# Start-up of layer 0: input tokens moved to another SBUF region, first normalised operand and first projection done in two token halves, row sums of squares shared between two engines, row-scale transpose moved behind the second projection

A Trainium2 kernel in raw Bass, reviewed for correctness before it was run.

## The reference

~~~python
import math
import jax, jax.numpy as jnp
from jax import lax
import numpy as np
D_MODEL = 1024
BATCH = 1
SEQ = 1024
DEPTH = 2
MEM_LEN = 256
A_HEADS = 8
A_HEAD_DIM = 64
IDX_HEADS = 4
IDX_DIM = 64
TOPK_MAX = 256
B_HEADS = 4
B_QK_DIM = 64
B_V_DIM = 2 * B_QK_DIM
MIX_WIDTH = A_HEADS * A_HEAD_DIM + B_HEADS * B_V_DIM
MEM_HEADS = 4
MEM_HEAD_DIM = D_MODEL // MEM_HEADS
D_FF = 2816
CONV_WIDTH = 3
ROPE_THETA = 500000.0
ROPE_FRACTION = 4
Q_BLOCK = 128
EPS = 1e-6
SPLITS = (A_HEADS * A_HEAD_DIM, A_HEAD_DIM, A_HEAD_DIM,
          IDX_HEADS * IDX_DIM, IDX_DIM, IDX_HEADS,
          2 * B_HEADS * B_QK_DIM, 2 * B_HEADS * B_QK_DIM, B_HEADS * B_V_DIM)
IN_WIDTH = sum(SPLITS)
kernel_name = 'hybrid_dsa_diffattn_convglu_trunk'
def _rms_norm(x, g):
    xf = x.astype(jnp.float32)
    y = xf * lax.rsqrt(jnp.mean(xf * xf, axis=-1, keepdims=True) + EPS)
    return (y * g.astype(jnp.float32)).astype(x.dtype)
def _rope_tables(positions, rot_dim):
    inv_freq = ROPE_THETA ** (-jnp.arange(0, rot_dim, 2, dtype=jnp.float32) / rot_dim)
    ang = positions.astype(jnp.float32)[..., None] * inv_freq
    return jnp.cos(ang), jnp.sin(ang)
def _partial_rope(t, cos, sin):
    rot = t.shape[-1] // ROPE_FRACTION
    half = rot // 2
    tr = t[..., :rot].astype(jnp.float32)
    t1, t2 = tr[..., :half], tr[..., half:]
    c = cos[:, :, None, :]
    s = sin[:, :, None, :]
    rotated = jnp.concatenate([t1 * c - t2 * s, t2 * c + t1 * s], axis=-1).astype(t.dtype)
    return jnp.concatenate([rotated, t[..., rot:]], axis=-1)
def _to_blocks(t):
    b, s = t.shape[:2]
    return t.reshape((b, s // Q_BLOCK, Q_BLOCK) + t.shape[2:]).swapaxes(0, 1)
def _from_blocks(t):
    nb, b, qb = t.shape[:3]
    return t.swapaxes(0, 1).reshape((b, nb * qb) + t.shape[3:])
def _dsa_attention(q_a, k_a, v_a, q_idx, k_idx, w_idx):
    seq = q_a.shape[1]
    n_sel = min(TOPK_MAX, seq // 4)
    key_pos = jnp.arange(seq)
    q_pos = key_pos.reshape(seq // Q_BLOCK, Q_BLOCK)
    def block(args):
        qa_b, qi_b, wi_b, qp = args
        causal = key_pos[None, :] <= qp[:, None]
        dots = jnp.einsum('bqhd,bkd->bqhk', qi_b, k_idx,
                          preferred_element_type=jnp.float32) * IDX_DIM ** -0.5
        score = jnp.einsum('bqhk,bqh->bqk', jax.nn.relu(dots),
                           wi_b.astype(jnp.float32)) * IDX_HEADS ** -0.5
        score = jnp.where(causal[None], score, -jnp.inf)
        _, sel = lax.top_k(score, n_sel)
        k_sel = jax.vmap(lambda t, i: t[i])(k_a, sel)
        v_sel = jax.vmap(lambda t, i: t[i])(v_a, sel)
        valid = sel <= qp[None, :, None]
        logits = jnp.einsum('bqhd,bqkd->bqhk', qa_b, k_sel,
                            preferred_element_type=jnp.float32) * A_HEAD_DIM ** -0.5
        logits = jnp.where(valid[:, :, None, :], logits, -jnp.inf)
        p = jax.nn.softmax(logits, axis=-1)
        return jnp.einsum('bqhk,bqkd->bqhd', p.astype(v_sel.dtype), v_sel)
    out = lax.map(block, (_to_blocks(q_a), _to_blocks(q_idx), _to_blocks(w_idx), q_pos))
    return _from_blocks(out)
def _diff_attention(q_b, k_b, v_b, lam):
    seq = q_b.shape[1]
    key_pos = jnp.arange(seq)
    q_pos = key_pos.reshape(seq // Q_BLOCK, Q_BLOCK)
    def block(args):
        qb_blk, qp = args
        causal = key_pos[None, :] <= qp[:, None]
        logits = jnp.einsum('bqhcd,bkhcd->bhcqk', qb_blk, k_b,
                            preferred_element_type=jnp.float32) * B_QK_DIM ** -0.5
        logits = jnp.where(causal, logits, -jnp.inf)
        p = jax.nn.softmax(logits, axis=-1)
        a = p[:, :, 0] - lam * p[:, :, 1]
        return jnp.einsum('bhqk,bkhe->bqhe', a.astype(v_b.dtype), v_b)
    return _from_blocks(lax.map(block, (_to_blocks(q_b), q_pos)))
def _memory_attention(xn, memn, w_q, w_kv, w_o):
    b, s, _ = xn.shape
    m = memn.shape[1]
    q = (xn @ w_q).reshape(b, s, MEM_HEADS, MEM_HEAD_DIM)
    k, v = jnp.split(memn @ w_kv, 2, axis=-1)
    k = k.reshape(b, m, MEM_HEADS, MEM_HEAD_DIM)
    v = v.reshape(b, m, MEM_HEADS, MEM_HEAD_DIM)
    logits = jnp.einsum('bqhd,bkhd->bhqk', q, k,
                        preferred_element_type=jnp.float32) * MEM_HEAD_DIM ** -0.5
    p = jax.nn.softmax(logits, axis=-1)
    o = jnp.einsum('bhqk,bkhd->bqhd', p.astype(v.dtype), v).reshape(b, s, D_MODEL)
    return o @ w_o
def _conv_glu(xn, w_gate_up, conv_w, conv_b, w_down):
    g, u = jnp.split(xn @ w_gate_up, 2, axis=-1)
    g = lax.conv_general_dilated(
        g, conv_w[:, None, :].astype(g.dtype), window_strides=(1,),
        padding=[(CONV_WIDTH - 1, 0)], dimension_numbers=('NWC', 'WIO', 'NWC'),
        feature_group_count=D_FF) + conv_b
    return (jax.nn.silu(g) * u) @ w_down
def setup_inputs(seed: int = 0) -> dict:
    key = jax.random.key(seed)
    ks = jax.random.split(key, 24)
    f32 = jnp.float32
    def nrm(k, shape, scale):
        return jax.random.normal(k, shape, f32) * scale
    def gain(k, shape):
        return 1.0 + 0.02 * jax.random.normal(k, shape, f32)
    offset = jax.random.randint(ks[2], (BATCH, 1), 0, 1024, dtype=jnp.int32)
    positions = offset + jnp.arange(SEQ, dtype=jnp.int32)[None, :]
    return {
        'x': nrm(ks[0], (BATCH, SEQ, D_MODEL), 1.0),
        'mem': nrm(ks[1], (BATCH, MEM_LEN, D_MODEL), 1.0),
        'positions': positions,
        'mix_norm_g': gain(ks[3], (DEPTH, D_MODEL)),
        'w_in': nrm(ks[4], (DEPTH, D_MODEL, IN_WIDTH), D_MODEL ** -0.5),
        'lambda_q1': nrm(ks[5], (DEPTH, B_QK_DIM), 0.1),
        'lambda_k1': nrm(ks[6], (DEPTH, B_QK_DIM), 0.1),
        'lambda_q2': nrm(ks[7], (DEPTH, B_QK_DIM), 0.1),
        'lambda_k2': nrm(ks[8], (DEPTH, B_QK_DIM), 0.1),
        'diff_norm_g': gain(ks[9], (DEPTH, B_V_DIM)),
        'w_out': nrm(ks[10], (DEPTH, MIX_WIDTH, D_MODEL), MIX_WIDTH ** -0.5),
        'mem_attn_norm_g': gain(ks[11], (DEPTH, D_MODEL)),
        'mem_norm_g': gain(ks[12], (DEPTH, D_MODEL)),
        'w_q_mem': nrm(ks[13], (DEPTH, D_MODEL, D_MODEL), D_MODEL ** -0.5),
        'w_kv_mem': nrm(ks[14], (DEPTH, D_MODEL, 2 * D_MODEL), D_MODEL ** -0.5),
        'w_o_mem': nrm(ks[15], (DEPTH, D_MODEL, D_MODEL), D_MODEL ** -0.5),
        'ffn_norm_g': gain(ks[16], (DEPTH, D_MODEL)),
        'w_gate_up': nrm(ks[17], (DEPTH, D_MODEL, 2 * D_FF), D_MODEL ** -0.5),
        'conv_w': nrm(ks[18], (DEPTH, CONV_WIDTH, D_FF), CONV_WIDTH ** -0.5),
        'conv_b': nrm(ks[19], (DEPTH, D_FF), 0.02),
        'w_down': nrm(ks[20], (DEPTH, D_FF, D_MODEL), D_FF ** -0.5),
        'final_norm_g': gain(ks[21], (D_MODEL,)),
    }
def reference(x, mem, positions, mix_norm_g, w_in, lambda_q1, lambda_k1, lambda_q2,
              lambda_k2, diff_norm_g, w_out, mem_attn_norm_g, mem_norm_g, w_q_mem,
              w_kv_mem, w_o_mem, ffn_norm_g, w_gate_up, conv_w, conv_b, w_down,
              final_norm_g):
    b, s, _ = x.shape
    split_points = [int(v) for v in np.cumsum(SPLITS)[:-1]]
    cos, sin = _rope_tables(positions, A_HEAD_DIM // ROPE_FRACTION)
    h = x
    for l in range(DEPTH):
        xn = _rms_norm(h, mix_norm_g[l])
        proj = xn @ w_in[l]
        q_a, k_a, v_a, q_i, k_i, w_i, q_b, k_b, v_b = jnp.split(proj, split_points, axis=-1)
        q_a = _partial_rope(q_a.reshape(b, s, A_HEADS, A_HEAD_DIM), cos, sin)
        k_a = _partial_rope(k_a.reshape(b, s, 1, A_HEAD_DIM), cos, sin)[:, :, 0]
        q_i = _partial_rope(q_i.reshape(b, s, IDX_HEADS, IDX_DIM), cos, sin)
        k_i = _partial_rope(k_i.reshape(b, s, 1, IDX_DIM), cos, sin)[:, :, 0]
        q_b = _partial_rope(q_b.reshape(b, s, 2 * B_HEADS, B_QK_DIM), cos, sin)
        q_b = q_b.reshape(b, s, B_HEADS, 2, B_QK_DIM)
        k_b = _partial_rope(k_b.reshape(b, s, 2 * B_HEADS, B_QK_DIM), cos, sin)
        k_b = k_b.reshape(b, s, B_HEADS, 2, B_QK_DIM)
        v_b = v_b.reshape(b, s, B_HEADS, B_V_DIM)
        out_a = _dsa_attention(q_a, k_a, v_a, q_i, k_i, w_i)
        lam_init = 0.8 - 0.6 * math.exp(-0.3 * l)
        lam = (jnp.exp(jnp.sum(lambda_q1[l].astype(jnp.float32) * lambda_k1[l].astype(jnp.float32)))
               - jnp.exp(jnp.sum(lambda_q2[l].astype(jnp.float32) * lambda_k2[l].astype(jnp.float32)))
               + lam_init)
        out_b = _diff_attention(q_b, k_b, v_b, lam)
        out_b = _rms_norm(out_b, diff_norm_g[l]) * (1.0 - lam_init)
        mixed = jnp.concatenate([out_a.reshape(b, s, -1), out_b.reshape(b, s, -1)], axis=-1)
        h = h + mixed @ w_out[l]
        h = h + _memory_attention(_rms_norm(h, mem_attn_norm_g[l]), _rms_norm(mem, mem_norm_g[l]),
                                  w_q_mem[l], w_kv_mem[l], w_o_mem[l])
        h = h + _conv_glu(_rms_norm(h, ffn_norm_g[l]), w_gate_up[l], conv_w[l], conv_b[l], w_down[l])
    return _rms_norm(h, final_norm_g)
_drawn_inputs = setup_inputs
def setup_inputs(seed=0):
    import zlib
    import numpy as np
    out = dict(_drawn_inputs(seed))
    spreads = {}
    factors = {'diff_norm_g': 3.555,
     'mem_attn_norm_g': 8.0,
     'mem_norm_g': 8.0,
     'ffn_norm_g': 3.036,
     'conv_b': 4.238,
     'final_norm_g': 2.742}
    for name, (base, spread) in spreads.items():
        noise = np.random.default_rng([zlib.crc32(name.encode()), seed]).standard_normal(out[name].shape)
        drawn = base * np.exp(spread * noise) if base else spread * noise
        out[name] = __import__('jax').numpy.asarray(drawn.astype(out[name].dtype))
    for name, factor in factors.items():
        out[name] = (out[name] * factor).astype(out[name].dtype)
    return out
~~~

## The kernel before

This version passed the check below.

Parts that the change does not touch are left out, as marked.

~~~python
from contextlib import ExitStack
import math
import numpy as np
import concourse.bass as bass
from concourse import mybir
DEPTH, T, D, MEM, F = 2, 1024, 1024, 256, 2816
P = 128
KC = D // P
NB = T // P
HALF = 512
A_HEADS, DH, I_HEADS, B_HEADS = 8, 64, 4, 4
TOPK = 256
EPS = 1e-6
NEG = -1.0e30
DN = 8
FG = [22 - 2 * DN]
NF = F // P
SEL = [qb for qb in range(NB) if (qb + 1) * P > TOPK]
SO = [P * qb * (qb + 1) // 2 for qb in range(NB)]
SC_W = P * NB * (NB + 1) // 2
HALF_ROT, REST = 8, 48
W_RA, W_RB, W_IQ, W_VA, W_KA = 14 * HALF_ROT, 16 * HALF_ROT, 5 * REST, DH + I_HEADS + REST, DH + I_HEADS
R_RA1, R_RA2, R_IQ = 0, W_RA, 2 * W_RA
R_VA = R_IQ + W_IQ
R_KB = R_VA + W_VA
R_RB1 = R_KB + 8 * REST
R_RB2 = R_RB1 + W_RB
R_QB = R_RB2 + W_RB
R_QA = R_QB + 8 * REST
C_VB = R_QA + 8 * REST
IN_W = C_VB + B_HEADS * P
G_MIX, G_MQ, G_MK, G_FF, G_DIFF = 0, 8, 16, 24, 32
G_CB, G_CW, G_LAM = 33, 33 + NF, 33 + 4 * NF
G_W = G_LAM + 4 * DH
# ... lines 35 to 46 left out
UNITS = weight_units()
U = len(UNITS)
U_AT = {(k, i): n for n, (k, i, _, _) in enumerate(UNITS)}
F0 = [2 * DN]
OM, DOWN = U_AT["om", 0], U_AT["down", (0, 0)]
PRODUCTS = [("B22", "a"), ("B11", "b"), ("X3", "a"), ("X4", "b"), ("X1", "c"), ("X6", "a"), ("X7", "b")]
NPR = len(PRODUCTS)
NQ = NPR * (NF - 1)
ND = NPR * DN
NW = NQ + ND
DN_SUMS = 2 * DN
DN_PRODUCTS = [("B22",), ("B11",), ("B12", "B22", -1), ("B21", "B11", -1), ("B11", "B12", 0), ("B21", "B22", 0), ("B11", "B22", 1)]
DN_ADDS = [[(0, 0, -1), (1, 1, 1)], [(0, 0, 1), (1, 1, -1)], [(0, 1, 1)], [(1, 0, 1)], [(1, 1, -1)], [(0, 0, -1)], [(0, 0, 1), (1, 1, -1)]]
DN_FIRST = (0, 1, NPR - 1)
SUMS = [0, 1, 4, 5, 6]
BLOCKS_AT = {m: [("X6", m)] for m in range(4)}
BLOCKS_AT.update({m: [("X4", m - 4), ("X3", m - 4)] for m in range(4, 7)})
BLOCKS_THEN = [[("X4", 3), ("X3", 3)], [("X1", k) for k in range(4)], [("X7", k) for k in range(4)]]
BLOCKS = sum((BLOCKS_AT[m] for m in range(7)), []) + sum(BLOCKS_THEN, [])
NBL = len(BLOCKS)
N_EARLY = sum(len(BLOCKS_AT[m]) for m in range(7))
# ... lines 68 to 72 left out
RAW_FIRST = [b for b in BLOCKS if b[0] in ("X1", "X3", "X4")]
SUM_FIRST = [b for b in BLOCKS if b[0][0] == "X"]
CHUNK_AT = [4, 5, 0, 1, 2, 3]
CHUNK_STEP = {4 * DN: [0, 1], 5 * DN + 6: [2, 3], 6 * DN + 4: [4, 5]}
# ... lines 77 to 81 left out
N_PROJ = U_AT["qa", 2] + 1
FIRST_ROW = {"ra": R_RA1, "iq": R_IQ, "va": R_VA, "kb": R_KB, "rb": R_RB1, "qb": R_QB, "qa": R_QA}
TILES = [n for n in range(N_PROJ) if UNITS[n][0] != "vb"]
TILE_ROW = {}
for _n in TILES:
    TILE_ROW[_n] = FIRST_ROW[UNITS[_n][0]] + sum(UNITS[_m][3] for _m in TILES if _m < _n and UNITS[_m][0] == UNITS[_n][0])
FROM_PSUM = ("qb", "qa")
# ... lines 89 to 92 left out
TILES_OF = {m: [r for r, n in enumerate(TILES) if section(n) == m] for m in range(N_PROJ + 1)}
VW_AFTER = U_AT["kb", 0]
MEM_AFTER = U_AT["iq", 1]
I_BLOCKS = {U_AT["kb", 0]: [7, 6], U_AT["kb", 1]: [5, 4], U_AT["kb", 2]: [3, 2]}
I_LAST = U_AT["kb", 2]
ROUNDS = {n: 2 for n in range(I_LAST + 2, N_PROJ)}
# ... lines 99 to 101 left out
STEPS = [(h, NB - 1 - i if h % 2 else i) for h in range(B_HEADS) for i in range(NB)]
STEP_AT = {step: u for u, step in enumerate(STEPS)}
POOL_SPLITS = range(U_AT["qb", 0], N_PROJ + 1)
B_STEPS = [u for u, (_, qb) in enumerate(STEPS) if qb < NB // 2][:32 - sum(ROUNDS.values())]
B_LATE = 3
KV_JOBS = 4 * KC
KV_B = {2: [0, 1], 3: [2, 3], 12: [4], 13: [5], 14: [6], 15: [7], 16: [8], 17: [9], 18: [10], 19: [11], 28: [12], 29: [13], 30: [14], 31: [15]}
KV_A = {1: [16, 17, 18], 2: [19, 20, 21], 8: [22, 23], 10: [24, 25], 12: [26, 27], 16: [28, 29, 30, 31]}
assert sorted(sum(KV_B.values(), []) + sum(KV_A.values(), [])) == list(range(KV_JOBS))
KV_SLOT = (N_PROJ + 1) % 2
# ... lines 112 to 125 left out
    return [(qb, g) for qb in reversed(range(NB)) for g in range(2)]
def layer_jobs(l):
    j = []
    for n in range(N_PROJ):
        kind, i, _, _ = UNITS[n]
        if kind != "vb":
            j.append(("unit", n))
        elif i[1] == 0:
            j += [("VB", i[0], 0), ("VB", i[0], 1)]
        if n == 0:
            j += [("ssq", 0), ("ssqc", 0)] if l else [("RT",)]
        j += [("TVW",)] * (n == VW_AFTER)
        j += [("TM0", 0), ("TM0", 1)] * (l == 0 and n == MEM_AFTER)
        j += [("I", qb, h) for qb in I_BLOCKS.get(n, []) for h in range(I_HEADS)]
    j += b_events()[:-B_LATE] + a_events()
    j += [("unit", U_AT["out", m]) for m in range(KC)]
    for kind, i in MEMORY:
        if kind == "qm":
            j.append(("unit", U_AT["qm", i]))
        else:
# ... lines 146 to 153 left out
OUT_ORDER = [5, 6, 7, 4, 0, 1, 2, 3]
MEMORY = [("qm", 0), ("ssqc", 1), ("qm", 1), ("qm", 2), ("SM", 0), ("qm", 3), ("qm", 4), ("SM", 1), ("qm", 5), ("qm", 6), ("qm", 7)]
# ... lines 156 to 179 left out
JOBS = [(0, "X", tb) for tb in range(NB)] + [(l, *job) for l in range(DEPTH) for job in layer_jobs(l)]
JOBS += [(DEPTH - 1, "Y", 0), (DEPTH - 1, "ssqc", 3)] + [(DEPTH - 1, "Y", tb) for tb in range(1, NB)]
J = {name: n for n, name in enumerate(JOBS)}
assert len(J) == len(JOBS)
SETS = 4
N_POOL = 3
FIRST_SEL = (B_HEADS - 1) * NB + 4
assert FIRST_SEL > B_STEPS[-1] + 1
BY_VEC, BY_ACT = SEL[:3], SEL[3:]
TAB_STEPS = 12
REFUSED = 16384.0
NORMS = 3
def program(nc, x, mem, pos, cols, gfin, w_in, w_out, w_q, w_kv, w_o, w_gu, w_dn, ident_in, vecs_in, cmask_in, h_spill, qk_spill, v_spill, cs_spill, act_spill, xm_spill, kv_spill, rows_sum, cols_sum, out):
    f32, f32r, i32, i16, u16, u8, i8 = (mybir.dt.float32, mybir.dt.float32r, mybir.dt.int32, mybir.dt.int16, mybir.dt.uint16, mybir.dt.uint8, mybir.dt.int8)
    ALU, ACT, AX = mybir.AluOpType, mybir.ActivationFunctionType, mybir.AxisListType
    ctx = ExitStack()
    with ctx:
        base = (nc.sbuf_base + 63) // 64 * 64
        def at(name, shape, dt, off):
            return nc.alloc_sbuf_tensor_at(name, shape, dt, offset=base + off)
        KB = 1024
        XH, XL, RING, TAB, HB, AB = 0, 32 * KB, 64 * KB, 88 * KB, 96 * KB, 128 * KB
        AB_W = 18496
        CONST = AB + AB_W * 4
        xs_hi = at("xs_hi", [P, KC, T], f32r, XH)
        xs_lo = at("xs_lo", [P, KC, T], f32r, XL)
        pt_a = at("pt_a", [P, 2, NB, HALF], f32, XH)
        p_a = at("p_a", [P, 2, 4, T], f32, XL)
        tok_in = at("tok_in", [P, NB, D], f32, XH)
        y_fin = at("y_fin", [P, KC, T], f32, XH)
        tok_out = at("tok_out", [P, NB, D], f32, XL)
        raw = [at(f"raw{s}", [P, KC * P], f32, RING + 4 * KB * s) for s in range(2)]
        w_hi = [at(f"w_hi{s}", [P, KC * P], f32r, RING + 8 * KB + 4 * KB * s) for s in range(2)]
        w_lo = [at(f"w_lo{s}", [P, KC * P], f32r, RING + 16 * KB + 4 * KB * s) for s in range(2)]
        cos_t = at("cos_t", [P, T], f32, TAB)
        sin_t = at("sin_t", [P, T], f32, TAB + 4 * KB)
        h_t = at("h_t", [P, KC, T], f32, HB)
        mixed = at("mixed", [P, KC, T], f32, HB)
# ... lines 218 to 291 left out
        w_sum = [at(f"w_sum{k}", [P, HALF], f32, TAB + 2 * KB * k) for k in range(2)]
        ang = ab("ang", [P, T], start=0)
        turns_i = ab("turns_i", [P, T], i32)
        turns = ab("turns", [P, T])
        pos_i = ab("pos_i", [P, T], i32)
        ident_f, cmask_f = ab("ident_f", [P, P]), ab("cmask_f", [P, P])
        neg_ang = ab("neg_ang", [P, T])
        lam_vec = ab("lam_vec", [P, DEPTH, 4 * DH])
        lam_j = ab("lam_j", [P, 2, DH])
        sq_tok = ab("sq_tok", [P, T])
        coff = [CONST]
        def cst(name, shape, dt=f32):
            t = at(name, shape, dt, coff[0])
            coff[0] += (int(np.prod(shape[1:])) * (1 if dt == u8 else 4) + 31) // 32 * 32
            return t
        ident_r, cmask_r = cst("ident_r", [P, P], f32r), cst("cmask_r", [P, P], f32r)
        ident, cmask = ident_r[:, :].bitcast(f32), cmask_r[:, :].bitcast(f32)
        ones = cst("ones", [P, P])
        vecs = cst("vecs", [P, 1])
# ... lines 311 to 343 left out
        ps = [ctx.enter_context(nc.psum_tensor(f"ps{s}", [P, T], f32)) for s in range(SETS)]
        sems = {}
        def sem(name):
            sems[name] = ctx.enter_context(nc.semaphore(name))
# ... lines 348 to 360 left out
             "mem_dma", "dve_step", "src_done", "idx_done",
             "exb_done", "xm_done", "kvhi_done", "kvlo_done", "qmhi_done", "pthi_done", "rcolm_ready", "sum_pool", "xm_out", "ab_ready", "rca_ready", "rstd_ready", "exa_done", "pa_pool", "pa_dve", "root_done", "lam_step", "ms_done",
             "memn_done", "out_read", "nbm_ready", "pm_ready", "gate_c", "conv_done", "silu_done",
             "ahi_done", "alo_done", "rsm_done", "sum_done", "phi_done", "plo_done", "product_done", "first_kept", "second_read", "c12_read", "c21_read", "gate_done", "ga_done", "xraw_done", "xsum_done", "up_read", "qhi_done", "qlo_done", "vb_read", "v_out", "idx_dma", "idx_rest",
             "qa_dma", "probe_done", "count_done", "low_done", "thr_done", "halves_go", "cs_out", "cs_in", "rcol_step", "rcol_ready", "xs_read", "scaled"))
        stack_dma = [sem(f"stack_dma{k}") for k in range(2)]
        v_dma = [sem(f"v_dma{k}") for k in range(2)]
        qa_last = sem("qa_last")
        xm_dma = sem("xm_dma")
        tok_sums = sem("tok_sums")
        mask_ready = sem("mask_ready")
        step_done, dsum_done, dhi_done, dlo_done, ddiff_done = (
            sem(n) for n in ("step_done", "dsum_done", "dhi_done", "dlo_done", "ddiff_done"))
        pre_copy, pre_sum = sem("pre_copy"), sem("pre_sum")
        dw_dma = [sem(f"dw_dma{k}") for k in range(4)]
        d2_dma = [sem(f"d2_dma{k}") for k in range(4)]
        quad_dma = {b: [sem(f"quad_{b}_{k}") for k in range(2)] for b in ("B22", "B11", "B12", "B21")}
        fr_dma = [sem(f"fr_dma{k}") for k in range(2)]
        kv_out = [sem(f"kv_out{k}") for k in range(2)]
# ... lines 380 to 386 left out
        NR = len(TILES)
# ... lines 388 to 405 left out
        X_MIX, X_OUT, X_QM, X_FF = 0, KC, 2 * KC, 3 * KC
# ... lines 407 to 415 left out
        def wait_full(eng, job, l=None):
            eng.wait_ge(full[J[name(job, l)] % SETS], J[name(job, l)] // SETS + 1)
        def wait_drained(eng, job, l=None):
            eng.wait_ge(drained[J[name(job, l)] % SETS], J[name(job, l)] // SETS + 1)
        def wait_unit(eng, g):
            l, n = divmod(g, U)
# ... lines 422 to 864 left out
        def _(act):
            now["layer"] = 0
            A = nc.scalar.activation
            def split_hi(n):
# ... lines 869 to 879 left out
                for ks in parts(g % U):
                    w = slice(ks[0] * c, (ks[-1] + 1) * c)
                    A(w_hi[s][:, w], raw[s][:, w], ACT.Copy).then_inc(hi_done, 1)
            def square(N, k):
                before = sums_before(0, N)
                if k >= 1 and 7 * before + k - 2 > 0:
                    act.wait_ge(acc_done, 7 * before + max(k - 2, 0))
                if k == 0 and before:
                    act.wait_ge(acc_done, 7 * before)
                    wait_full(act, ("ssqc" if N % NORMS == 2 else "ssq", (N - 1) % NORMS), (N - 1) // NORMS)
                A(acc[:, :] if k == 0 else sq[:, k % 2, :], h_t[:, k, :], ACT.Square).then_inc(sq_done, 1)
            def gained(l, at, k):
                A(xs_hi[:, k, :], h_t[:, k, :], ACT.Copy, scale=packs[:, l, at + k:at + k + 1]).then_inc(xhi_done, 1)
            def root(i):
                job = ("ssq", i)
# ... lines 895 to 898 left out
            def root_columns(i):
                job, r = ("ssqc", i), now["layer"] + i // NORMS
                wait_full(act, job)
                A(rcol_l[:, :], bank(job)[:, 0:NB], ACT.Ln, scale=1.0 / D, bias=eps[:, 0:1]).then_inc(drained_of(job), 1)
                wait_drained(act, job)
                if i == 1:
                    A(rcol_m[:, :], rcol_l[:, :], ACT.Exp, scale=-0.5).then_inc(rcolm_ready, 1)
                    return
                A(rcol[:, :], rcol_l[:, :], ACT.Exp, scale=-0.5).then_inc(rcol_ready, 1)
                act.wait_ge(rcol_ready, r + 1)
            def roots_in():
                rows, cols = ("ssq", 0), ("ssqc", 0)
                wait_full(act, rows)
                A(rstd_in[:, :], bank(rows)[:, :], ACT.Ln, scale=1.0 / D, bias=eps[:, 0:1]).then_inc(drained_of(rows), 1)
                wait_full(act, cols)
                A(rcol_l[:, :], bank(cols)[:, 0:NB], ACT.Ln, scale=1.0 / D, bias=eps[:, 0:1]).then_inc(drained_of(cols), 1)
                wait_drained(act, rows)
                A(rstd_in[:, :], rstd_in[:, :], ACT.Exp, scale=-0.5).then_inc(rstd_ready, 1)
                wait_drained(act, cols)
                A(rcol[:, :], rcol_l[:, :], ACT.Exp, scale=-0.5).then_inc(rcol_ready, 1)
                act.wait_ge(rcol_ready, now["layer"] + 1)
            def rows_in():
                job = ("RT",)
                wait_full(act, job)
                A(rstd_in[:, :], bank(job)[:, :], ACT.Copy).then_inc(drained_of(job), 1)
                wait_drained(act, job)
                act.sem_inc(rstd_ready, 1)
                act.wait_ge(rcol_ready, 1)
                act.wait_ge(tab_step, TAB_STEPS)
                A(cs_raw[:, 1, :], ang[:, :], ACT.Sin).then_inc(tab_step, 1)
                A(cs_raw[:, 0, :], turns[:, :], ACT.Sin).then_inc(tab_step, 1)
            def evacuate_t(h, qb):
                job, u = ("T", h, qb), STEP_AT[h, qb]
                c = u % 4
                wait_full(act, job)
                if u > 3:
                    wait_full(act, ("V", *STEPS[u - 4]))
                A(pt_b[:, 0:qb + 1, c * P:(c + 1) * P], bank(job)[:, 0:(qb + 1) * P].rearrange("p (k q) -> p k q", q=P),
                  ACT.Copy).then_inc(drained_of(job), 1)
            def evacuate_v(h, qb):
                job = ("V", h, qb)
# ... lines 940 to 943 left out
                A(out_b[:, h, qb, :], src, ACT.Copy, scale=rcb[:, u, 0:1])
                A(sq_junk[:, u % 4, :], src, ACT.Square, scale=rcb[:, u, 0:1], accum_out=ssb[:, at_col:at_col + 1]).then_inc(drained_of(job), 1)
            rounds = [0]
            def count_above():
# ... lines 948 to 951 left out
                for b, qb in enumerate(BY_ACT):
                    w = (qb + 1) * P
                    A(signs[:, a:a + w], keys(nv + b), ACT.Sign, scale=-1.0, bias=probe[:, nv + b:nv + b + 1],
                      accum_out=below[:, nv + b:nv + b + 1]).then_inc(count_done, 1)
                    a += w
                if r == 16:
                    lower_halves()
            def lower_halves():
                act.wait_ge(halves_go, now["layer"] + 1)
                act.wait_ge(cs_out, 16)
                for b, qb in reversed(list(enumerate(SEL))):
                    w = (qb + 1) * P
                    half = score[:, SO[qb]:SO[qb] + w].bitcast(u16).rearrange("p (n h) -> p n h", h=2)[:, :, 0]
                    A(low_keys(b), half, ACT.Identity, scale=low_scale[:, b:b + 1], bias=low_bias[:, b:b + 1]).then_inc(low_done, 1)
            act.dma_start(ident_f[:, :], ident_in).then_inc(ident_dma, 16)
            act.dma_start(vecs[:, :], vecs_in).then_inc(pos_dma, 16)
            act.dma_start(pos_i[:, :], pos).then_inc(pos_dma, 16)
            act.dma_start(packs[:, :, :], cols[:, :, 0:G_LAM].rearrange("l p c -> p l c")).then_inc(pack_dma, 16)
            act.dma_start(cmask_f[:, :], cmask_in).then_inc(const_dma, 16)
            act.dma_start(gf[:, :], gfin).then_inc(const_dma, 16)
            for tb in range(NB):
                job = ("X", tb)
                wait_full(act, job)
                A(h_t[:, :, tb * P:(tb + 1) * P], bank(job)[:, :].rearrange("p (k t) -> p k t", t=P), ACT.Copy).then_inc(drained_of(job), 1)
                if tb == 1:
                    act.dma_start(lam_vec[:, :, :], cols[:, :, G_LAM:G_W].rearrange("l p c -> p l c")).then_inc(const_dma, 16)
                if tb == NB - 3:
                    split_hi(0)
            for tb in range(NB - SETS, NB):
                wait_drained(act, ("X", tb))
            act.wait_ge(pack_dma, 16)
            act.wait_ge(tok_sums, NB)
            for k in range(KC):
                gained(0, G_MIX, k)
            A(rcol_l[:, :], rcol_l[:, :], ACT.Ln, scale=1.0 / D, bias=eps[:, 0:1]).then_inc(rcol_step, 1)
            act.wait_ge(rcol_step, 1)
            A(rcol[:, :], rcol_l[:, :], ACT.Exp, scale=-0.5).then_inc(rcol_ready, 1)
            for l in range(DEPTH):
                now["layer"] = l
                pack = packs[:, l, :]
                rounds[0] = 0
                split_hi(1)
                if l:
                    roots_in()
                else:
                    rows_in()
                if l == 0:
                    act.wait_ge(lam_step, 2 * DEPTH)
                    A(lam_e[:, :], lam_s[:, :], ACT.Exp).then_inc(lam_step, 1)
                    act.wait_ge(tab_step, TAB_STEPS + 2)
                    act.dma_start(cs_spill[:, :, :], cs_raw[:, :, :]).then_inc(cs_out, 16)
                    act.dma_start(mem_tok[:, :, :], mem[0, :, :].rearrange("(b p) d -> p b d", p=P)).then_inc(mem_dma, 16)
                def memory_scales():
                    act.wait_ge(mem_dma, 16)
                    for b in range(2):
                        A(xm_st[0][:, b, :], mem_tok[:, b, :], ACT.Square, accum_out=ssm[:, b:b + 1]).then_inc(ms_done, 1)
                    act.wait_ge(ms_done, 2)
                    A(sdm[:, :], ssm[:, :], ACT.Ln, scale=1.0 / D, bias=eps[:, 0:1]).then_inc(ms_done, 1)
                    act.wait_ge(ms_done, 3)
                    A(rsm[:, :], sdm[:, :], ACT.Exp, scale=-0.5).then_inc(ms_done, 1)
                def high_part(r):
# ... lines 1013 to 1021 left out
                    after(act, hi_out[slot], 16 * (r // 2))
                    A(t_hi[slot][rows, :], src[rows, :], ACT.Copy).then_inc(qhi_done, 1)
                def index_relus(blocks, c):
                    for qb in blocks:
                        w = (qb + 1) * P
# ... lines 1027 to 1038 left out
                        job = ("VB", p, i)
                        wait_full(act, job)
                        for j in range(4):
                            tb = 4 * i + j
                            ins = A(dst[:, :, tb * P:(tb + 1) * P], bank(job)[:, 2 * P * j:2 * P * (j + 1)].rearrange("p (h d) -> p h d", d=P),
                                    ACT.Copy, scale=rcol[:, tb:tb + 1])
                        ins.then_inc(drained_of(job), 1)
                seen = 0
                for n in range(1, N_PROJ + 1):
                    if n + 1 not in POOL_SPLITS and n not in (VW_AFTER + 1, N_PROJ):
                        split_hi(n + 1)
                    for r in TILES_OF[n]:
                        high_part(r)
                    if l == 0 and n == MEM_AFTER - 1:
                        memory_scales()
                    if n == VW_AFTER + 1:
                        job = ("TVW",)
                        wait_full(act, job)
                        cols_vw = bank(job)[:, :].rearrange("p (t d) -> p t d", d=P)
                        A(va[:, :, :], cols_vw[:, :, 0:DH], ACT.Copy)
                        A(wi[:, :, :], cols_vw[:, :, DH:DH + I_HEADS], ACT.Copy).then_inc(drained_of(job), 1)
                        after(act, spill_dma, 16 * KC)
                    seen = index_relus(I_BLOCKS.get(n - 1, [])[:1], seen)
# ... lines 1062 to 1068 left out
                for ev in b_events()[:-B_LATE]:
                    if ev[0] == "S" and ev[3] == 1:
                        h, qb = ev[1], ev[2]
                        u, n = STEP_AT[h, qb], (qb + 1) * P
                        for c in range(2):
                            wait_drained(act, ("S", h, qb, c))
                            A(exps(2 * u + c)[:, 0:n], exps(2 * u + c)[:, 0:n], ACT.Exp, scale=-1.0, bias=nbb[:, u % 2, c:c + 1],
                              accum_out=smb[:, u % 2, c:c + 1]).then_inc(exb_done, 1)
                    elif ev[0] == "S" and STEP_AT[ev[1], ev[2]] - 1 in B_STEPS:
                        count_above()
# ... lines 1079 to 1087 left out
                for ev in a_events():
                    v = units.index((ev[1], ev[2])) if ev[0] in ("SA", "TA") else None
                    if ev[0] == "SA":
# ... lines 1091 to 1093 left out
                        A(p_a[:, g, i, 0:n], p_a[:, g, i, 0:n], ACT.Exp, scale=-1.0, bias=nba[:, v % 2, i:i + 1],
                          accum_out=sma[:, v % 2, i:i + 1]).then_inc(exa_done, 1)
                        if (v, i) == (0, 3):
                            root_heads()
# ... lines 1098 to 1302 left out
        def _(dve):
            now["layer"] = 0
            V = nc.vector
# ... lines 1306 to 1352 left out
            def low_part(r):
# ... lines 1354 to 1357 left out
                if UNITS[n][0] in FROM_PSUM:
                    V.tensor_tensor(t_lo[slot][rows, :], bank(("unit", n))[rows, :], t_hi[slot][rows, :].bitcast(f32), ALU.subtract).then_inc(qlo_done, 1)
                    after(dve, qlo_done, r + 1)
                    dve.sem_inc(drained_of(("unit", n)), 1)
                else:
                    V.tensor_tensor(t_lo[slot][rows, :], source(r)[rows, :], t_hi[slot][rows, :].bitcast(f32), ALU.subtract).then_inc(qlo_done, 1)
            def wait_src(r):
                after(dve, src_done, r + 1)
# ... lines 1366 to 1369 left out
            def tab(ins):
                tw[0] += 1
                ins.then_inc(tab_step, 1)
                dve.wait_ge(tab_step, tw[0])
            dve.wait_ge(ident_dma, 16)
            V.tensor_copy(ident_r[:, :], ident_f[:, :]).then_inc(const_done, 1)
            def token_sum(tb):
                dve.wait_ge(x_dma[tb], 16)
                V.tensor_tensor_reduce(out=sq_tok[:, :], in0=tok_in[:, tb, :], in1=tok_in[:, tb, :], scale=1.0, scalar=0.0, op0=ALU.mult, op1=ALU.add,
                                       accum_out=rcol_l[:, tb:tb + 1]).then_inc(tok_sums, 1)
                dve.wait_ge(tok_sums, tb + 1)
            for tb in range(2):
                token_sum(tb)
            dve.wait_ge(pos_dma, 32)
            tab(V.tensor_copy(turns[:, :], pos_i[:, :]))
            tab(V.tensor_scalar(ang[:, :], turns[:, :], vecs[:, 0:1], None, ALU.mult))
            for tb in range(2, NB):
                token_sum(tb)
            dve.wait_ge(pack_dma, 16)
            for k in range(KC):
                gained_low(0, G_MIX, 0, k)
            tab(V.tensor_scalar(turns_i[:, :], ang[:, :], 1.0 / (2 * math.pi), None, ALU.mult))
            tab(V.tensor_copy(turns[:, :], turns_i[:, :]))
            c1, c2 = 6.28125, 0.0019350051879882812
            c3 = 2 * math.pi - c1 - c2
            for c in (c1, c2, c3):
                tab(V.scalar_tensor_tensor(ang[:, :], turns[:, :], -c, ang[:, :], ALU.mult, ALU.add))
            tab(V.tensor_scalar(ang[:, :], ang[:, :], 3.1415925, -3.1415925, ALU.min, ALU.max))
            tab(V.tensor_scalar(neg_ang[:, :], ang[:, :], -1.0, None, ALU.mult))
            tab(V.tensor_tensor(turns[:, :], ang[:, :], neg_ang[:, :], ALU.max))
            tab(V.tensor_scalar(turns[:, :], turns[:, :], -1.0, math.pi / 2, ALU.mult, ALU.add))
            tab(V.tensor_scalar(turns[:, :], turns[:, :], math.pi / 2, -math.pi / 2, ALU.min, ALU.max))
            assert tw[0] == TAB_STEPS
            dve.wait_ge(const_dma, 48)
            V.tensor_copy(cmask_r[:, :], cmask_f[:, :]).then_inc(const_done, 1)
            for l in range(DEPTH):
                for i in range(2):
                    a, c = 2 * DH * i, 2 * l + i
                    V.tensor_tensor_reduce(out=lam_j[:, i, :], in0=lam_vec[:, l, a:a + DH], in1=lam_vec[:, l, a + DH:a + 2 * DH], scale=1.0,
                                           scalar=0.0, op0=ALU.mult, op1=ALU.add, accum_out=lam_s[:, c:c + 1]).then_inc(lam_step, 1)
                    dve.wait_ge(lam_step, c + 1)
            dve.wait_ge(lam_step, 2 * DEPTH + 1)
# ... lines 1412 to 1417 left out
            for l in range(DEPTH):
# ... lines 1419 to 1421 left out
                if l == 0:
                    dve.wait_ge(tab_step, TAB_STEPS + 2)
                else:
                    dve.wait_ge(cs_in, 16 * l)
# ... lines 1426 to 1428 left out
                def query_scales():
                    dve.wait_ge(rcol_ready, l + 1)
                    mark(V.tensor_scalar(qs[:, :], rcol[:, :], DH ** -0.5, None, ALU.mult))
                    mark(V.tensor_scalar(nqs[:, :], rcol[:, :], -DH ** -0.5, None, ALU.mult))
# ... lines 1433 to 1437 left out
                at = {"round": 0}
                def first_probe(half):
                    at["probe"] = mark(V.memset(probe[:, :], (0.0 if half == 0 else 32768.0) - 0.5))
                def offer():
# ... lines 1442 to 1928 left out
                for g, ng in enumerate(FG):
                    for m in range(KC):
# ... lines 1931 to 1934 left out
                        else:
                            wait_drained(dve, ("unit", U_AT["down", (g, m)]))
                            V.tensor_scalar(y_fin[:, m, :], h_t[:, m, :], gf[:, m:m + 1], None, ALU.mult).then_inc(y_done, 1)
                        if m >= 2:
                            add_square(NORMS * (l + 1), m - 1)
                if l + 1 < DEPTH:
                    gained_low(l + 1, G_MIX, 0, KC - 1)
                add_square(NORMS * (l + 1), KC - 1)
            dve.wait_ge(rcol_ready, DEPTH + 1)
            for tb in range(1, NB, 2):
                job = ("Y", tb)
# ... lines 1946 to 1948 left out
        def _(pe):
            now["layer"] = 0
            M = nc.tensor.matmul
            def claim(job):
                j = J[name(job)]
                if j >= SETS:
                    pe.wait_ge(drained[j % SETS], j // SETS)
                return ps[j % SETS]
            def project(n, hi=xs_hi, lo=xs_lo, cols=T, ready=None, chunk_read=None, chunks=None, order=None):
                _, _, kc, c = UNITS[n]
                g = now["layer"] * U + n
# ... lines 1960 to 1964 left out
                for at, k in enumerate(order):
# ... lines 1966 to 1969 left out
                    x_hi, x_lo = [chunk_at(part, chunks + k) for part in range(2)] if chunks is not None else (hi[:, k, :], lo[:, k, :])
                    for w, xs in ((w_hi, (x_hi, x_lo)), (w_lo, (x_hi,))):
                        for part, xt in enumerate(xs):
                            for a, b in halves:
                                ins = M(dst[0:c, a:b], w[s][:, k * c:(k + 1) * c], xt[:, a:b],
                                        start=(at == 0 and w is w_hi and part == 0), stop=(at == kc - 1 and w is w_lo))
                    if chunk_read and at < kc - 1:
                        ins.then_inc(chunk_read, 1)
                ins.then_inc(full_of(job), 1)
            def project_values(p, h):
                n = U_AT["vb", (p, h)]
                g = now["layer"] * U + n
                s, c, kc = g % 2, UNITS[n][3], UNITS[n][2]
                sets = [claim(("VB", p, i)) for i in range(2)] if h == 0 else [bank(("VB", p, i)) for i in range(2)]
                wait_lows(pe, g)
                for tb in range(NB):
                    dst, t = sets[tb // 4][:, (tb % 4) * c:(tb % 4 + 1) * c], slice(tb * P, (tb + 1) * P)
                    for k in range(kc):
                        kk, w = h * kc + k, slice(k * c, (k + 1) * c)
# ... lines 1989 to 1991 left out
                    if h == 1 and tb % 4 == 3:
                        ins.then_inc(full_of(("VB", p, tb // 4)), 1)
                if h == 0:
                    ins.then_inc(vb_read, 1)
            def project_memory(j):
# ... lines 1997 to 2001 left out
                for k in range(KC):
                    w, t = fr[f % 2][:, k * P:(k + 1) * P], xm[b][:, k * P:(k + 1) * P]
                    lhs, rhs = (w, t) if f < KC else (t, w)
                    ins = M(dst[:, 0:P], lhs, rhs, start=(k == 0), stop=(k == KC - 1))
                ins.then_inc(full_of(("KV", j)), 1)
            def sum_squares(dst, src, rows=slice(0, P)):
                for a in (0, HALF):
                    ins = M(dst[rows, a:a + HALF], ones[:, rows], src[:, a:a + HALF], start=True, stop=True)
                return ins
            def ssq(i):
                job = ("ssq", i)
                dst = claim(job)
                pe.wait_ge(acc_done, 7 * (sums_before(now["layer"], i) + 1))
                sum_squares(dst, acc).then_inc(full_of(job), 1)
            def ssq_columns(i):
                job = ("ssqc", i)
                dst = claim(job)
                pe.wait_ge(acc_done, 7 * (sums_before(now["layer"], i) + 1))
                for tb in range(NB):
                    ins = M(dst[:, tb:tb + 1], acc[:, tb * P:(tb + 1) * P], ones[:, 0:1], start=True, stop=True)
                ins.then_inc(full_of(job), 1)
            def turn(job, src, tb):
                dst = claim(job)
                for k in range(KC):
                    ins = nc.tensor.transpose(dst[:, k * P:(k + 1) * P], src(k), ident)
                ins.then_inc(full_of(job), 1)
            def turn_rows():
                job = ("RT",)
                dst = claim(job)
                pe.wait_ge(rcol_ready, 1)
                for tb in range(NB):
                    ins = nc.tensor.transpose(dst[:, tb * P:(tb + 1) * P], rcol[:, tb:tb + 1].to_broadcast([P, P]), ident)
                ins.then_inc(full_of(job), 1)
            def scores(dst, q, k_hi, k_lo, n, last=True):
                for a in range(0, n, HALF):
                    b = min(a + HALF, n)
                    M(dst[:, a:b], q, k_hi[:, a:b], start=True, stop=False)
                    ins = M(dst[:, a:b], q, k_lo[:, a:b], start=False, stop=last or b < n)
                return ins
            pe.wait_ge(const_done, 1)
            for tb in range(NB):
                pe.wait_ge(x_dma[tb], 16)
                turn(("X", tb), lambda k: tok_in[:, tb, k * P:(k + 1) * P], tb)
            for l in range(DEPTH):
                now["layer"] = l
                if l == 0:
                    for tb in range(NB - SETS, NB):
                        wait_drained(pe, ("X", tb))
                project(0, ready=lambda k: after(pe, xlo_done, X_MIX + k + 1))
                if l:
                    ssq(0)
                    ssq_columns(0)
                else:
                    turn_rows()
                for n in range(1, N_PROJ):
                    kind, i, _, _ = UNITS[n]
                    if kind == "vb":
                        project_values(*i)
                    else:
                        project(n)
                    if l == 0 and n == MEM_AFTER:
                        for b in range(2):
                            job = ("TM0", b)
                            dst = claim(job)
                            pe.wait_ge(memn_done, b + 1)
                            for k in range(KC):
                                ins = nc.tensor.transpose(dst[:, k * P:(k + 1) * P], mem_tok[:, b, k * P:(k + 1) * P], ident)
                            ins.then_inc(full_of(job), 1)
                    if n == VW_AFTER:
                        job = ("TVW",)
                        dst = claim(job)
                        wait_drained(pe, ("unit", U_AT["va", 0]))
                        for tb in range(NB):
                            ins = nc.tensor.transpose(dst[:, tb * P:tb * P + W_KA], y[TILES.index(U_AT["va", 0]) % 2][0:W_KA, tb * P:(tb + 1) * P],
                                                      ident[0:W_KA, 0:W_KA])
                        ins.then_inc(full_of(job), 1)
                        after(pe, idx_dma, 16 * 18)
                    if n == VW_AFTER + 1:
                        after(pe, idx_rest, 16 * 6)
                    for qb in I_BLOCKS.get(n, []):
                        for h in range(I_HEADS):
                            job = ("I", qb, h)
                            scores(claim(job), q_idx[:, h, qb * P:(qb + 1) * P], k_idx[:, 0, :], k_idx[:, 1, :],
                                   (qb + 1) * P).then_inc(full_of(job), 1)
                def turn_differences(dst, h, qb):
                    u = STEP_AT[h, qb]
# ... lines 2088 to 2254 left out
def kernel(x, mem, positions, mix_norm_g, w_in, lambda_q1, lambda_k1, lambda_q2, lambda_k2, diff_norm_g, w_out,
# ... lines 2256 to 2290 left out
    args = [nc.dram_tensor(k, a.shape, mybir.dt.from_np(a.dtype), kind="ExternalInput").ap() for k, a in arrays.items()]
    spill = nc.dram_tensor("h_spill", (KC, P, T), mybir.dt.float32, kind="Internal").ap()
    qk_spill = nc.dram_tensor("qk_spill", (2, C_VB, T), mybir.dt.float32, kind="Internal").ap()
    v_spill = nc.dram_tensor("v_spill", (B_HEADS, P, T), mybir.dt.float32, kind="Internal").ap()
    act_spill = nc.dram_tensor("act_spill", (NF, P, T), mybir.dt.float32, kind="Internal").ap()
    xm_spill = nc.dram_tensor("xm_spill", (DEPTH, 2, P, D), mybir.dt.float32, kind="Internal").ap()
    kv_spill = nc.dram_tensor("kv_spill", (2 * KC, P, MEM), mybir.dt.float32, kind="Internal").ap()
    rows_sum = nc.dram_tensor("rows_sum", (DEPTH, DN * P, D), mybir.dt.float32, kind="Internal").ap()
    cols_sum = nc.dram_tensor("cols_sum", (DEPTH, 2 * DN * P, HALF), mybir.dt.float32, kind="Internal").ap()
    out = nc.dram_tensor("out", (1, T, D), mybir.dt.float32, kind="ExternalOutput").ap()
    cs_spill = nc.dram_tensor("cs_spill", (P, 2, T), mybir.dt.float32, kind="Internal").ap()
# ... lines 2302 to 2305 left out
~~~

## The change

The change shortens the time before the first projection of layer 0. With `tok_in` in the scratch region, the scaled operands `xs_hi` and `xs_lo` can be written for the first 512 tokens while the other 512 are still being transposed, and `project_halves` consumes each half as it arrives. The Scalar engine takes over the sums of squares of the last four token blocks. The row-scale transpose `RT` moves behind unit 1, so the Tensor engine does not wait for the scales before it has projected two units.

~~~diff
--- before.py
+++ after.py
@@ -131,10 +131,9 @@
         if kind != "vb":
             j.append(("unit", n))
         elif i[1] == 0:
             j += [("VB", i[0], 0), ("VB", i[0], 1)]
-        if n == 0:
-            j += [("ssq", 0), ("ssqc", 0)] if l else [("RT",)]
+        j += [("ssq", 0), ("ssqc", 0)] * (n == 0 and l > 0) + [("RT",)] * (n == 1 and l == 0)
         j += [("TVW",)] * (n == VW_AFTER)
         j += [("TM0", 0), ("TM0", 1)] * (l == 0 and n == MEM_AFTER)
         j += [("I", qb, h) for qb in I_BLOCKS.get(n, []) for h in range(I_HEADS)]
     j += b_events()[:-B_LATE] + a_events()
@@ -204,9 +203,8 @@
         xs_hi = at("xs_hi", [P, KC, T], f32r, XH)
         xs_lo = at("xs_lo", [P, KC, T], f32r, XL)
         pt_a = at("pt_a", [P, 2, NB, HALF], f32, XH)
         p_a = at("p_a", [P, 2, 4, T], f32, XL)
-        tok_in = at("tok_in", [P, NB, D], f32, XH)
         y_fin = at("y_fin", [P, KC, T], f32, XH)
         tok_out = at("tok_out", [P, NB, D], f32, XL)
         raw = [at(f"raw{s}", [P, KC * P], f32, RING + 4 * KB * s) for s in range(2)]
         w_hi = [at(f"w_hi{s}", [P, KC * P], f32r, RING + 8 * KB + 4 * KB * s) for s in range(2)]
@@ -297,9 +295,11 @@
         ident_f, cmask_f = ab("ident_f", [P, P]), ab("cmask_f", [P, P])
         neg_ang = ab("neg_ang", [P, T])
         lam_vec = ab("lam_vec", [P, DEPTH, 4 * DH])
         lam_j = ab("lam_j", [P, 2, DH])
-        sq_tok = ab("sq_tok", [P, T])
+        sq_tok, sq_late = ab("sq_tok", [P, T]), ab("sq_late", [P, T])
+        tok_in = ab("tok_in", [P, NB, D], start=AB_W - 2 * T - NB * D)
+        assert AB_W - 2 * T - NB * D >= 7 * T + 1024
         coff = [CONST]
         def cst(name, shape, dt=f32):
             t = at(name, shape, dt, coff[0])
             coff[0] += (int(np.prod(shape[1:])) * (1 if dt == u8 else 4) + 31) // 32 * 32
@@ -366,9 +366,10 @@
         stack_dma = [sem(f"stack_dma{k}") for k in range(2)]
         v_dma = [sem(f"v_dma{k}") for k in range(2)]
         qa_last = sem("qa_last")
         xm_dma = sem("xm_dma")
-        tok_sums = sem("tok_sums")
+        tok_sums, tok_squares = sem("tok_sums"), sem("tok_squares")
+        x0_hi, x0_lo = sem("x0_hi"), sem("x0_lo")
         mask_ready = sem("mask_ready")
         step_done, dsum_done, dhi_done, dlo_done, ddiff_done = (
             sem(n) for n in ("step_done", "dsum_done", "dhi_done", "dlo_done", "ddiff_done"))
         pre_copy, pre_sum = sem("pre_copy"), sem("pre_sum")
@@ -917,17 +918,17 @@
                 wait_drained(act, cols)
                 A(rcol[:, :], rcol_l[:, :], ACT.Exp, scale=-0.5).then_inc(rcol_ready, 1)
                 act.wait_ge(rcol_ready, now["layer"] + 1)
             def rows_in():
+                act.wait_ge(rcol_ready, 1)
+                act.wait_ge(tab_step, TAB_STEPS)
+                A(cs_raw[:, 1, :], ang[:, :], ACT.Sin).then_inc(tab_step, 1)
+                A(cs_raw[:, 0, :], turns[:, :], ACT.Sin).then_inc(tab_step, 1)
                 job = ("RT",)
                 wait_full(act, job)
                 A(rstd_in[:, :], bank(job)[:, :], ACT.Copy).then_inc(drained_of(job), 1)
                 wait_drained(act, job)
                 act.sem_inc(rstd_ready, 1)
-                act.wait_ge(rcol_ready, 1)
-                act.wait_ge(tab_step, TAB_STEPS)
-                A(cs_raw[:, 1, :], ang[:, :], ACT.Sin).then_inc(tab_step, 1)
-                A(cs_raw[:, 0, :], turns[:, :], ACT.Sin).then_inc(tab_step, 1)
             def evacuate_t(h, qb):
                 job, u = ("T", h, qb), STEP_AT[h, qb]
                 c = u % 4
                 wait_full(act, job)
@@ -968,35 +969,47 @@
             act.dma_start(pos_i[:, :], pos).then_inc(pos_dma, 16)
             act.dma_start(packs[:, :, :], cols[:, :, 0:G_LAM].rearrange("l p c -> p l c")).then_inc(pack_dma, 16)
             act.dma_start(cmask_f[:, :], cmask_in).then_inc(const_dma, 16)
             act.dma_start(gf[:, :], gfin).then_inc(const_dma, 16)
-            for tb in range(NB):
-                job = ("X", tb)
-                wait_full(act, job)
-                A(h_t[:, :, tb * P:(tb + 1) * P], bank(job)[:, :].rearrange("p (k t) -> p k t", t=P), ACT.Copy).then_inc(drained_of(job), 1)
-                if tb == 1:
-                    act.dma_start(lam_vec[:, :, :], cols[:, :, G_LAM:G_W].rearrange("l p c -> p l c")).then_inc(const_dma, 16)
-                if tb == NB - 3:
+            def tokens_out(blocks):
+                for tb in blocks:
+                    job = ("X", tb)
+                    wait_full(act, job)
+                    A(h_t[:, :, tb * P:(tb + 1) * P], bank(job)[:, :].rearrange("p (k t) -> p k t", t=P), ACT.Copy).then_inc(drained_of(job), 1)
+                for tb in blocks:
+                    wait_drained(act, ("X", tb))
+            def gained_half(half, k):
+                t = slice(HALF * half, HALF * half + HALF)
+                A(xs_hi[:, k, t], h_t[:, k, t], ACT.Copy, scale=packs[:, 0, G_MIX + k:G_MIX + k + 1]).then_inc((x0_hi, xhi_done)[half], 1)
+            act.dma_start(lam_vec[:, :, :], cols[:, :, G_LAM:G_W].rearrange("l p c -> p l c")).then_inc(const_dma, 16)
+            tokens_out(range(NB // 2))
+            act.wait_ge(pack_dma, 16)
+            for k in range(KC):
+                gained_half(0, k)
+                if k == 2:
                     split_hi(0)
-            for tb in range(NB - SETS, NB):
-                wait_drained(act, ("X", tb))
-            act.wait_ge(pack_dma, 16)
-            act.wait_ge(tok_sums, NB)
+            tokens_out(range(NB // 2, NB))
             for k in range(KC):
-                gained(0, G_MIX, k)
+                gained_half(1, k)
+            split_hi(1)
+            for tb in range(NB // 2, NB):
+                act.wait_ge(x_dma[tb], 16)
+                A(sq_late[:, :], tok_in[:, tb, :], ACT.Square, accum_out=rcol_l[:, tb:tb + 1]).then_inc(tok_squares, 1)
+                act.wait_ge(tok_squares, tb - NB // 2 + 1)
+            act.wait_ge(tok_sums, NB // 2)
             A(rcol_l[:, :], rcol_l[:, :], ACT.Ln, scale=1.0 / D, bias=eps[:, 0:1]).then_inc(rcol_step, 1)
             act.wait_ge(rcol_step, 1)
             A(rcol[:, :], rcol_l[:, :], ACT.Exp, scale=-0.5).then_inc(rcol_ready, 1)
             for l in range(DEPTH):
                 now["layer"] = l
                 pack = packs[:, l, :]
                 rounds[0] = 0
-                split_hi(1)
                 if l:
+                    split_hi(1)
                     roots_in()
-                else:
+                if l == 0:
+                    split_hi(2)
                     rows_in()
-                if l == 0:
                     act.wait_ge(lam_step, 2 * DEPTH)
                     A(lam_e[:, :], lam_s[:, :], ACT.Exp).then_inc(lam_step, 1)
                     act.wait_ge(tab_step, TAB_STEPS + 2)
                     act.dma_start(cs_spill[:, :, :], cs_raw[:, :, :]).then_inc(cs_out, 16)
@@ -1044,9 +1057,9 @@
                                     ACT.Copy, scale=rcol[:, tb:tb + 1])
                         ins.then_inc(drained_of(job), 1)
                 seen = 0
                 for n in range(1, N_PROJ + 1):
-                    if n + 1 not in POOL_SPLITS and n not in (VW_AFTER + 1, N_PROJ):
+                    if n + 1 not in POOL_SPLITS and n not in (VW_AFTER + 1, N_PROJ) and l + n > 1:
                         split_hi(n + 1)
                     for r in TILES_OF[n]:
                         high_part(r)
                     if l == 0 and n == MEM_AFTER - 1:
@@ -1382,13 +1395,17 @@
                 token_sum(tb)
             dve.wait_ge(pos_dma, 32)
             tab(V.tensor_copy(turns[:, :], pos_i[:, :]))
             tab(V.tensor_scalar(ang[:, :], turns[:, :], vecs[:, 0:1], None, ALU.mult))
-            for tb in range(2, NB):
+            for tb in range(2, NB // 2):
                 token_sum(tb)
             dve.wait_ge(pack_dma, 16)
-            for k in range(KC):
-                gained_low(0, G_MIX, 0, k)
+            for half in range(2):
+                t = slice(HALF * half, HALF * half + HALF)
+                for k in range(KC):
+                    dve.wait_ge((x0_hi, xhi_done)[half], k + 1)
+                    V.scalar_tensor_tensor(xs_lo[:, k, t], h_t[:, k, t], packs[:, 0, G_MIX + k:G_MIX + k + 1], xs_hi[:, k, t].bitcast(f32),
+                                           ALU.mult, ALU.subtract).then_inc((x0_lo, xlo_done)[half], 1)
             tab(V.tensor_scalar(turns_i[:, :], ang[:, :], 1.0 / (2 * math.pi), None, ALU.mult))
             tab(V.tensor_copy(turns[:, :], turns_i[:, :]))
             c1, c2 = 6.28125, 0.0019350051879882812
             c3 = 2 * math.pi - c1 - c2
@@ -1975,8 +1992,21 @@
                                         start=(at == 0 and w is w_hi and part == 0), stop=(at == kc - 1 and w is w_lo))
                     if chunk_read and at < kc - 1:
                         ins.then_inc(chunk_read, 1)
                 ins.then_inc(full_of(job), 1)
+            def project_halves():
+                job, c = ("unit", 0), UNITS[0][3]
+                dst = claim(job)
+                wait_lows(pe, 0)
+                for half in range(2):
+                    t = slice(HALF * half, HALF * half + HALF)
+                    for k in range(KC):
+                        pe.wait_ge((x0_lo, xlo_done)[half], k + 1)
+                        w = slice(k * c, (k + 1) * c)
+                        M(dst[0:c, t], w_hi[0][:, w], xs_hi[:, k, t], start=(k == 0), stop=False)
+                        M(dst[0:c, t], w_hi[0][:, w], xs_lo[:, k, t], start=False, stop=False)
+                        ins = M(dst[0:c, t], w_lo[0][:, w], xs_hi[:, k, t], start=False, stop=(k == KC - 1))
+                ins.then_inc(full_of(job), 1)
             def project_values(p, h):
                 n = U_AT["vb", (p, h)]
                 g = now["layer"] * U + n
                 s, c, kc = g % 2, UNITS[n][3], UNITS[n][2]
@@ -2043,23 +2073,22 @@
                 pe.wait_ge(x_dma[tb], 16)
                 turn(("X", tb), lambda k: tok_in[:, tb, k * P:(k + 1) * P], tb)
             for l in range(DEPTH):
                 now["layer"] = l
-                if l == 0:
-                    for tb in range(NB - SETS, NB):
-                        wait_drained(pe, ("X", tb))
-                project(0, ready=lambda k: after(pe, xlo_done, X_MIX + k + 1))
                 if l:
+                    project(0, ready=lambda k: after(pe, xlo_done, X_MIX + k + 1))
                     ssq(0)
                     ssq_columns(0)
                 else:
-                    turn_rows()
+                    project_halves()
                 for n in range(1, N_PROJ):
                     kind, i, _, _ = UNITS[n]
                     if kind == "vb":
                         project_values(*i)
                     else:
                         project(n)
+                    if l == 0 and n == 1:
+                        turn_rows()
                     if l == 0 and n == MEM_AFTER:
                         for b in range(2):
                             job = ("TM0", b)
                             dst = claim(job)
~~~

## The check

The check is the build for the chip, then a run in the instruction-level simulator with its race detector on. The run must end, and the outputs must be finite and agree with the reference within bounds. The ways it can end:

A. it passes
B. a data race: two accesses to the same memory (SBUF, PSUM or DRAM) that nothing orders, a PSUM bank conflict among them
C. a semaphore race: a wait that different increments can meet, or an increment or clear that is not ordered with a wait and can change what the wait sees
D. deadlock or hang: instructions wait on each other for ever, whether the build finds the cycle, the simulator stops, or the run times out
E. NaN or inf turns up in an output or on the way
F. wrong values: finite, but they differ from the reference by more than the check allows
G. a read of memory that was never written or still holds another tile's data, or an access out of bounds
H. the build refuses the kernel: no space, an operand or instruction that the hardware rules do not allow, or a check of the builder such as low-precision accumulation
I. the chip stops the program with an error

## The review, before the run

**Placement of `tok_in`.** It starts at word 18496 - 2048 - 8192 = 8256 and ends at 16448. The start-up buffers from `ang` through `sq_late` take 7·1024 + 256 + 512 + 128 = 8064 words, so they end below it. The last 2·T words of the region stay free. `xs_hi` no longer shares bytes with `tok_in`, so the old wait for all token sums before writing `xs_hi` is not needed.

**End of life of `tok_in`.** It has three readers.
- The transposes are closed by ACT's `wait_drained(act, ("X", tb))`.
- The four DVE sums are closed by `act.wait_ge(tok_sums, NB // 2)`.
- The ACT squares are closed by the `tok_squares` waits.

All three precede `rcol_ready` and `rstd_ready` on ACT. ACT's load of `mem_tok` comes later still. Draining a projection needs `rstd_in`, so those writes are ordered too. The exposure is an omitted early write into words 8256 to 16448 by Pool or a DMA queue; nothing shown makes one.

**Half operands.** `tokens_out(range(NB // 2))` waits for its own drains before `gained_half(0, k)` reads `h_t`. DVE waits on `x0_hi` or `xhi_done` at k+1, and PE waits on `x0_lo` or `xlo_done` at k+1. Each semaphore gets exactly eight increments here. `xhi_done` and `xlo_done` therefore keep their per-layer totals for later `after(...)` waits, and half 1 finishes last, so they still imply a complete chunk. ACT writes `h_t` columns 512 and up while DVE reads 0 to 511; the bytes are disjoint.

**PSUM.** Jobs are now X0–X7, unit 0 (8, set 0), unit 1 (9, set 1), RT (10, set 2), unit 2 (11, set 3). PE issues them in that order. The first three claims need X4, X5 and X6 drained. The removed PE waits on X drains are covered by `claim`. Each half of unit 0 is 512 fp32, one 2 KiB bank, with its own `start=(k == 0)`. As the Trainium skill's PSUM page says, that flag clears only the bank written, so half 1 cannot disturb half 0. The three hi/lo products match `project`.

**Deadlock.** ACT runs `split_hi(2)` before `rows_in`.
- That split needs unit 0 finished, to free `w_hi[0]`, and `raw[0]` reloaded.
- Unit 0 needs `x0_lo`, `xlo_done` and the low weights. DVE's part comes before its `lam_step` wait.
- RT needs unit 1, whose `split_hi(1)` ACT has already issued, and `rcol_ready`, also issued earlier.
- DVE's wait for `lam_step` 5 needs `rows_in`, but PE needs no DVE drain until unit 3 claims set 0.

The low split of unit 0 cannot sit behind DVE's `lam_step` wait, because the old order would already have hung. The old code also issued `split_hi(2)` before any `high_part`, so the reload does not depend on those. No cycle appears.

**Split count.** `l + n > 1` skips only l=0, n=1, the split already issued. Layer 1 keeps `split_hi(1)` and its own `split_hi(2)`.

**Row statistics.** DVE writes `rcol_l` columns 0–3 and ACT writes 4–7. `sq_late` reuse is fenced by `tok_squares`. All eight columns are complete before `Ln`.

**Other counts.** `const_dma` still totals 48. `tab_step` still has 12 DVE steps and then two ACT Sins, and ACT waits for 12 first. Moving the Sins before RT changes no buffer they read.

**Numerics.** ACT Square with an accumulator is fp32 and already serves the memory norm. The change in rounding is tiny; only near-ties in the top-k could notice it.

**Build.** There are three new semaphores. The visible names leave room.

**Least trust:** the new `tok_in` range against early writers in the omitted Pool and DMA code.

Chances: A 87%, B 4%, C 1%, D 3%, E 1%, F 2%, G 1%, H 1%, I 0%.

Forecast: A

## The result

The version passed the check. It also gave the right result on a Trainium2 chip.

## Which parts matter

Each of these was run through the same check:

- the change without its part at lines 921 to 985 (from `job = ("RT",)`) of the kernel before: deadlocked ("DeadlockException: Deadlock detected! / simulate(): machine quiescent with 65 timeline(s) still parked — deadlock: /   core 0 I-14633: parked on DeviceAcquire { device: Engine { engine: PE, component: WAIT_STAGE }, role: OTHER, parts: DeviceParts { mask: 65535, mode: 0 } }")

## Why

The riskiest part is the new hand-over of operands among three engines, and the run with a part left out bears on it. The new ACT code increments `x0_hi` eight times for half 0 and `xhi_done` eight times for half 1. DVE waits with `dve.wait_ge((x0_hi, xhi_done)[half], k + 1)` and increments `x0_lo` or `xlo_done`. PE waits with `pe.wait_ge((x0_lo, xlo_done)[half], k + 1)`. On each of these semaphores the thresholds run from 1 to 8, and the start-up code makes eight increments.

Without the change's part at lines 921 to 985, ACT keeps its old order: evacuate eight blocks, then `act.wait_ge(tok_sums, NB)`, then `gained`. DVE now runs two and then two more `token_sum` calls, so `tok_sums` stops at 4, and DVE then waits for `x0_hi`. Nothing in that version increments `x0_hi`, and nothing raises `tok_sums` to 8. PE, past its turns, waits in `project_halves`, at the latest on `x0_lo`, which DVE would raise only after its own wait. By the code this is a set of waits with missing producers, not a slot cycle. The tool text shows PE's wait stage among 65 parked timelines and names no semaphore. The same run removes the reordering of `rows_in`, but the hang comes before `rows_in`, so that reordering is not tested.

Row sums: DVE writes `rcol_l` columns 0 to 3 and ACT writes columns 4 to 7. ACT waits on `tok_squares` after each square and on `act.wait_ge(tok_sums, NB // 2)` before `Ln`. All eight columns are therefore complete. Dropping that last wait would let `Ln` read DVE's columns unordered (not run).

`tok_in` occupies words 8256 to 16448. The start-up buffers end at 8064, within the asserted bound of 7·T + 1024 = 8192. Its readers all finish before `rcol_ready`: the PE transposes through the X drains, the DVE sums through `tok_sums`, the ACT squares through `tok_squares`. The move is what lets `xs_hi` be written while later blocks are still being read. With `tok_in` left at `XH`, half 0 of `xs_hi` would overwrite tokens still to be transposed or squared (not run).

PSUM: `claim` makes unit 0 wait for X0 and X4 to be drained. Each half has 512 fp32 columns, one bank, with its own `start=(k == 0)`. The Trainium skill's PSUM page states that such a flag clears only the bank written, over the quadrants touched. Had only half 0 carried the flag, half 1 would have added onto the transposed tokens in those columns of its bank whose bits were still set, since an fp32 transpose sets the bits of the columns it writes (not run).

Order around `RT`: on PE it now follows unit 1. ACT issues `split_hi(1)` and the `rcol` exponential before `rows_in` waits for it. `split_hi(2)` also comes before `rows_in`; since it reuses slot 0, it needs unit 0 finished and its raw buffer reloaded (its waits are in lines left out). The term `l + n > 1` skips exactly the split already issued; without it, unit 2 would be split twice and `hi_done` would run ahead (not run).

One link is not visible: `RT` also needs the low part of unit 1's weights. DVE stops at `dve.wait_ge(lam_step, 2 * DEPTH + 1)` until ACT has passed `rows_in`. If that low split stood on DVE after this wait, DVE, ACT and PE would wait in a ring. The passing run shows that it does not, but the code printed does not say which engine makes it. Nothing shown separates the effects of the `tok_in` move, the split order and the `RT` move.

## On a chip

The version gave the right result on a Trainium2 chip, so what stays open is other timings than those seen there. The Trainium skill's VectorE page reports that a ScalarE accumulator output used as the next operation's `scale` operand without a semaphore is read stale on silicon. Here `Ln` reads the new sums as its input, and the waits on `tok_squares` order that read after the squares.

## The review in hindsight

The forecast was right. What carried it was counting producers against thresholds: eight increments on each of the four operand semaphores, four on `tok_sums` against `NB // 2`, and the readers of `tok_in` listed one by one. The run without the ACT part deadlocked, which fits the reading that these counts are joint obligations of ACT, DVE and PE.

One step in the deadlock section has a real gap. The review wrote "The low split of unit 0 cannot sit behind DVE's `lam_step` wait, because the old order would already have hung." That holds for unit 0, because the old `RT` came after unit 0 on PE. The new `RT` comes after unit 1, so the same question arises for unit 1's low split, and the old order gives no answer: there `RT` preceded unit 1. The sentence "No cycle appears" therefore rested on an unexamined dependency. The printed `if l == 0 and n == 1: turn_rows()` after `project(n)` shows that the dependency is new. The passing run closes it.

## What to carry to other kernels

When a producer is split into halves or moved to another engine, count increments against every threshold on each engine again; here the change with its ACT part left out deadlocked. When a step is moved later in one engine's order, list what now precedes it, because an argument from the old order covers only the old predecessors. When an accumulation is split over two PSUM banks, check that each bank's first matmul carries the start flag, since that flag clears only its own bank.
